# A change to a kernel

A Trainium2 kernel in raw Bass. Each change is traced through the code before it is run; then its result is given, and at the end why.

## The inputs

From the reference program:

~~~python
D_MODEL = 1024
BATCH = 1
SEQ = 256
DEPTH = 2
GRID_W = 64
CTX_LEN = 256
EPS = 1e-6
N_HEADS = 8
Q_LORA = 384
KV_LORA = 256
QK_NOPE = 64
QK_ROPE = 32
V_HEAD = 64
ROPE_BASE = 10000.0
Q_BLOCK = 128
ATTN_SCALE = (QK_NOPE + QK_ROPE) ** -0.5
HY_WIDTH = 512
HY_EMB = 17
HY_FILTER_HIDDEN = 64
HY_DECAY_MIN = -math.log(1e-2) / 1.5
HY_DECAY_MAX = -math.log(1e-2) / 0.3
D_FF = 2816
N_EXPERTS = 8
TOP_K = 2
N_DENSE = (DEPTH + 1) // 2
N_MOE = DEPTH // 2
KV_START = Q_LORA
HY_START = KV_START + KV_LORA + QK_ROPE
GATE_START = HY_START + 3 * HY_WIDTH
IN_COLS = GATE_START + 2 * D_MODEL
DEPTH_2 = 1
CHUNK = 64
LEFT_CHUNKS = 8
BAND = (LEFT_CHUNKS + 1) * CHUNK
ATT_HEADS = 8
ATT_HEAD_DIM = 64
ATT_WIDTH = ATT_HEADS * ATT_HEAD_DIM
MAX_REL = 128
LRU_WIDTH = D_MODEL
LRU_BLOCKS = 16
LRU_BLOCK = LRU_WIDTH // LRU_BLOCKS
CONV_WIDTH = 4
LRU_C = 8.0
N_SUB = 3
PROJ_SIZES = (ATT_WIDTH, ATT_WIDTH, ATT_WIDTH, LRU_WIDTH, LRU_WIDTH, D_MODEL, D_MODEL)
def setup_inputs(seed=0):
    out = dict(first_inputs(seed))
    for name, value in second_inputs(seed + 1).items():
        if name != "x":
            out[name + "_2"] = value
    return out
def setup_inputs(seed=0):
    import zlib
    import numpy as np
    out = dict(_drawn_inputs(seed))
    spreads = {}
    factors = {'ctx': 3.884,
     'norm1_g': 4.102,
     'norm2_g': 16.256,
     'q_norm_g': 8.0,
     'kv_norm_g': 8.0,
     'hy_short_b': 5.704,
     'hy_b1': 5.701,
     'hy_b2': 4.954,
     'hy_freq': 8.0,
     'hy_decay': 5.527,
     'final_g': 7.539,
     'norm_post_2': 8.615,
     'conv_b_2': 3.459,
     'lru_ba_2': 59.457,
     'lru_bx_2': 26.516}
    for name, (base, spread) in spreads.items():
        noise = np.random.default_rng([zlib.crc32(name.encode()), seed]).standard_normal(out[name].shape)
        drawn = base * np.exp(spread * noise) if base else spread * noise
        out[name] = __import__('jax').numpy.asarray(drawn.astype(out[name].dtype))
    for name, factor in factors.items():
        out[name] = (out[name] * factor).astype(out[name].dtype)
    return out
~~~

## The kernel

This version passes the check below. Parts that the changes do not touch are left out, as marked.

~~~python
import math
from contextlib import ExitStack
import numpy as np
import concourse.bass as bass
from concourse import mybir
ALU = mybir.AluOpType
ACT = mybir.ActivationFunctionType
AX = mybir.AxisListType
F32 = mybir.dt.float32
F32R = mybir.dt.float32r
U32 = mybir.dt.uint32
P = 128
D = 1024
S = 256
NC = D // P
NH = 8
# ... lines 17 to 23 left out
HALF = DFF // P // 2
# ... lines 25 to 31 left out
MAXREL = 128
# ... lines 33 to 49 left out
def pass_table():
    order = [("X0", 3, "D"), ("X1", 4, "D"), ("S", 5, "A")]
# ... lines 52 to 55 left out
    order += [(f"HT{GB-1}", 3 + (GB - 1) % 2, "D"), ("DA", 6, "A"), ("DB", 7, "D")]
    order += [(f"O{j}", (5, 0, 1, 2)[j], "D") for j in range(4)]
    chunks, ends, step, rank, slot = {}, [], 0, {"A": 0, "D": 0}, 0
    last = {}
    for name, bank, owner in order:
# ... lines 61 to 71 left out
        rank[owner] += 1
        chunks[name] = dict(bank=bank, owner=owner, end=step, rank=rank[owner], before=last.get(bank))
        last[bank] = name
    for c in chunks.values():
        c["wraps"] = c["before"] is None
        if c["wraps"]:
            c["before"] = last[c["bank"]]
    assert len(ends) == PSLOTS
    return chunks, ends, step, rank
# ... lines 81 to 97 left out
class Plan:
    def __init__(self):
        self.c, self.name = [], {}
        self.tiles = 0
        self.steps = 0
        self.slot_end = {}
        self.rank = {"A": 0, "D": 0}
# ... lines 105 to 110 left out
    def chunk(self, name, owner, tiles=0, mod=False):
        if mod:
            self.mod_end += [self.steps + j + 1 for j in range(NC // 2)]
            self.steps += NC // 2 - 1
        t0 = self.tiles
        t1 = t0 + tiles
        for t in range(t0, t1):
            if t % TPS == TPS - 1 and t != t1 - 1:
                self.steps += 1
                self.slot_end[t // TPS] = self.steps
        self.steps += 1
        if tiles and t1 % TPS == 0:
            self.slot_end[t1 // TPS - 1] = self.steps
        self.order += [("split", s) for s in range(-(-t0 // TPS), -(-t1 // TPS))]
        self.tiles = t1
        self.rank[owner] += 1
        self.name[name] = len(self.c)
        self.c.append(dict(name=name, owner=owner, t0=t0, t1=t1, end=self.steps, rank=self.rank[owner]))
        self.complete.append(t1 // TPS)
    def loop(self, name, times):
# ... lines 131 to 135 left out
        self.loops[name] = dict(slot=s0, chunk=len(self.c), step=self.steps, A=self.rank["A"],
                                D=self.rank["D"], half=2 + sum(v["times"] for v in self.loops.values()), times=times)
        for q in range(times):
            for f in range(HALF):
                self.chunk(f"{name}.{q}.g{f}", "A", TPS)
# ... lines 141 to 143 left out
    def passes(self):
        chunks, ends, steps, rank = pass_table()
# ... lines 146 to 149 left out
        assert min(self.rank["A"] - rank["A"], self.rank["D"] - rank["D"]) >= 0
        self.caps.append(s0)
        self.moe = dict(slot=s0, step=self.steps, A=self.rank["A"], D=self.rank["D"], chunks=chunks, ends=ends,
                        per=dict(step=steps, **rank))
        self.steps += steps * PASSES
        for k in "AD":
            self.rank[k] += rank[k] * PASSES
# ... lines 157 to 159 left out
        for i in range(BANKS):
            self.c.append(dict(name=f"drained{i}", owner="D", t0=self.tiles, t1=self.tiles, end=self.steps,
                               rank=self.rank["D"]))
            self.name[f"drained{i}"] = len(self.c) - 1
            self.complete.append(self.tiles // TPS)
    def side(self):
# ... lines 166 to 170 left out
            self.chunk(f"modT{b-1}", "D")
        if b < NMODB:
            self.chunk(f"mod{b}", "A", mod=True)
        self.mods = b + 1
    def __getitem__(self, name):
        return self.c[self.name[name]]
def attention_order(label, tiles):
    items = [(hp, qt, hh) for hp in range(NH // 2) for qt in range(tiles) for hh in range(2)]
    return items
def make_plan():
# ... lines 181 to 194 stand in the diff
    for l in range(2):
        L = f"L{l}"
        p.chunk(f"{L}.n1", "D")
        for i in range(KVC):
            p.chunk(f"{L}.kv{i}", "D", NC)
        p.chunk(f"{L}.kr", "D", NC)
        for i in range(QC):
            p.chunk(f"{L}.q{i}", "D", NC)
        p.chunk(f"{L}.nkv", "D")
        p.chunk(f"{L}.nq", "D")
        for i in range(4):
            p.chunk(f"{L}.uk{i}", "A", KVC)
        for i in range(4):
            p.chunk(f"{L}.uv{i}", "A", 2 * 4 if i == 3 else 0)
# ... lines 209 to 229 left out
        for n in range(NC):
            p.chunk(f"{L}.ga{n}", "A", NC)
            p.chunk(f"{L}.ba{n}", "D", 4)
            p.chunk(f"{L}.gh{n}", "A", NC)
# ... lines 234 to 245 left out
        else:
            for q in range(2):
                for f in range(HALF):
                    p.chunk(f"{L}.ff.{q}.g{f}", "A", NC)
# ... lines 250 to 258 left out
    for j in range(3):
# ... lines 260 to 262 left out
        else:
            for n in range(8):
                p.chunk(f"B.qk{n}", "A", NC)
            for t in range(2):
                p.chunk(f"B.v{t}", "A", 1 if t == 1 else 31)
# ... lines 268 to 270 left out
            for n in range(NC):
                p.chunk(f"B.ra{n}", "A")
                p.chunk(f"B.rx{n}", "A")
            for n in range(NC):
                p.chunk(f"B.yr{n}", "A", NC)
            for n in range(NC):
                p.chunk(f"B.ga{n}", "A", NC)
                p.chunk(f"B.ba{n}", "D", 4)
                p.chunk(f"B.gh{n}", "A", NC)
# ... lines 280 to 284 left out
    p.load_at = {key: g for g, key in enumerate(p.order) if key[0] == "mod" or key[1] < p.moe["slot"]}
# ... lines 286 to 289 left out
def build(nc, io):
# ... lines 291 to 293 left out
    with ExitStack() as ctx:
# ... lines 295 to 313 left out
        small = sb("small", [P, 96])
# ... lines 315 to 319 left out
        def view(at, n, width, dt=F32):
            v = (arena if dt is F32 else rounded)[:, at:at + n * width]
            return v.rearrange("p (n w) -> p n w", n=n)
# ... lines 323 to 332 left out
        pe_step = sem("pe_step")
        act_free = sem("act_free")
        dve_free = sem("dve_free")
        free_of = {"A": act_free, "D": dve_free}
# ... lines 337 to 370 left out
        lru_d = sem("lru_d")
        lru_a = sem("lru_a")
# ... lines 373 to 376 left out
        d_link = sem("d_link")
# ... lines 378 to 392 left out
        def wait_chunk(eng, name):
            eng.wait_ge(pe_step, plan[name]["end"])
        def wait_free(eng, name):
            eng.wait_ge(free_of[plan[name]["owner"]], plan[name]["rank"])
        def bank(name):
            return ps[:, plan.name[name] % BANKS, :]
        def load_no(s):
            return plan.load_at.get(("split", s), NMOD + s)
        def rank_of(eng, name, q, prior=False):
            c = PC[name]
            o = c["owner"]
            eng.wait_ge(free_of[o], q * per[o] + (M[o] + c["rank"] - (per[o] if prior else 0)))
        def pass_chunk(eng, name, q):
            eng.wait_ge(pe_step, q * per["step"] + (M["step"] + PC[name]["end"]))
        def pass_bank(name):
            return ps[:, PC[name]["bank"], :]
# ... lines 409 to 420 left out
        def _(sp):
# ... lines 422 to 427 left out
            first = [k for k in plan.order if k in plan.load_at]
            for g, (kind, i) in enumerate(first):
                if g >= RAW:
                    emptied(first[g - RAW])
# ... lines 432 to 463 left out
        def _(pe):
# ... lines 465 to 472 left out
            def lin(name, mov, T, norm=None):
                begin(name)
                c = plan[name]
                for i, t in enumerate(range(c["t0"], c["t1"])):
# ... lines 477 to 484 left out
                    o = bank(name)[:, 0:T]
# ... lines 486 to 492 left out
            def mean_square(label, sq, n, T):
                begin(label)
                for k in range(n):
                    pe.wait_ge(sq_ready, sq_at(label, k + 1))
                    mm = pe.matmul(bank(label)[:, 0:T], ones, sq[:, k, :], start=(k == 0), stop=(k == n - 1))
                step(mm)
            def mod_block(b):
                begin(f"mod{b}")
                cact = Vv("c3").rearrange("p (k r) -> p k r", k=NC)
                for k in range(NC):
# ... lines 503 to 506 left out
                    mm = pe.matmul(bank(f"mod{b}")[32 * j:32 * j + 32, :], cact[:, k, :],
# ... lines 508 to 511 left out
            def mod_turn(b):
                begin(f"modT{b}")
                wait_free(pe, f"mod{b}")
                for q in range(4):
                    mm = pe.transpose(bank(f"modT{b}")[:, q * P:(q + 1) * P], modrow[:, b % 2, q * P:(q + 1) * P],
                                      ident)
                step(mm)
            mods = [0]
            def side():
                b = mods[0]
                if b > NMODB:
                    return
                if b:
                    mod_turn(b - 1)
# ... lines 526 to 532 stand in the diff
                    begin(f"{l}.S{i}")
                    qa, ka, nk = qk(*items[i])
                    step(pe.matmul(bank(f"{l}.S{i}")[:, 0:nk], qa, ka, start=True, stop=True))
                def turn(i):
                    begin(f"{l}.PT{i}")
# ... lines 538 to 544 stand in the diff
                    hp, qt, hh = items[i]
                    o = f"{l}.O{i//2}"
                    if hh == 0:
                        begin(o)
                    wait_free(pe, f"{l}.PT{i}")
                    nk = qk(*items[i])[2]
                    h = 2 * hp + hh
                    for c in range(nk // P):
                        mm = pe.matmul(bank(o)[64 * hh:64 * hh + 64, 0:P], vt[:, c, h * VH:(h + 1) * VH],
                                       pT[:, i % 2, c * P:(c + 1) * P], start=(c == 0), stop=(c == nk // P - 1),
                                       skip_group_check=True, tile_position=(0, 64 * hh))
# ... lines 556 to 564 stand in the diff
                        out(i - 1)
            def feed_forward(name, T, t0):
                L = plan.loops[name]
                for sem_, key in ((act_free, "A"), (dve_free, "D")):
                    pe.wait_ge(sem_, L[key])
                hid_h = view(FF_AT, HALF, T, F32R)
                hid_l = view(FF_AT + HALF * T, HALF, T, F32R)
                with pe.Fori(0, L["times"]) as q:
                    for c in range(HCHUNKS):
                        owner, rank = ("A", c // 2) if c < 2 * HALF and c % 2 == 0 else \
                            ("D", c // 2 if c < 2 * HALF else c - HALF)
# ... lines 576 to 578 left out
                        elif b < 2 * HALF and b % 2 == 0:
                            pe.wait_ge(act_free, q * HA + (L["A"] + b // 2 + 1))
# ... lines 581 to 585 left out
                        nk = HALF if down else NC
                        for i in range(nk):
# ... lines 588 to 600 left out
                            mm = pe.matmul(o, wl, xh, start=False, stop=(i == nk - 1))
                            if r == TPS - 1 or i == nk - 1:
                                mm.then_inc(pe_step, 1)
                st["step"] = plan[f"{name}.{L['times']-1}.d{NC-1}"]["end"]
            def experts(hrow):
                pe.wait_ge(act_free, M["A"])
# ... lines 607 to 612 left out
                def one(q, expert):
# ... lines 614 to 656 left out
                    for f in range(2 * GB):
# ... lines 658 to 660 left out
                        for j, name in enumerate(("DA", "DB")):
# ... lines 662 to 683 left out
                pe.wait_ge(act_free, M["A"] + PASSES * per["A"])
# ... lines 685 to 689 left out
            for l, q0, T in LAYERS:
# ... lines 691 to 707 left out
                for i in range(4):
                    begin(f"{L}.uv{i}")
                    pe.wait_ge(lo_ready, s + 1)
                    o = bank(f"{L}.uv{i}")
# ... lines 712 to 725 left out
                def qk(hp, qt, hh):
                    h = 2 * hp + hh
                    nk = S if l == 0 and qt < 2 else 2 * S
                    return qT[0:QD, h, qt * P:(qt + 1) * P], kT[0:QD, h, 0:nk], nk
                attention(L, T // P, qk, view(8192, 4, 512), view(15360, 2, 512), view(14336, 2, 512))
# ... lines 731 to 733 left out
                step(pe.matmul(bank(f"f{l}.a")[0:FH, 0:S], arena[0:EMB, fw:fw + 64], arena[0:EMB, fw + 128:fw + 384],
# ... lines 735 to 737 left out
                step(pe.matmul(bank(f"f{l}.b")[0:FH, 0:S], arena[0:FH, fw + 64:fw + 128],
                               arena[0:FH, fw + 384:fw + 640], start=True, stop=True))
                pe.wait_ge(filt_a, 3 * l + 3)
                for t in range(4):
                    begin(f"f{l}.h{t}")
                    step(pe.matmul(bank(f"f{l}.h{t}"), arena[0:FH, fw + 640 + (t // 2) * P:fw + 640 + (t // 2 + 1) * P],
# ... lines 744 to 747 left out
                for c in range(HYC):
                    for t in range(4):
                        mm = pe.matmul(bank(f"f{l}.sum")[:, c:c + 1], ab[:, t, c * P:(c + 1) * P], ones[:, 0:1],
# ... lines 751 to 755 left out
                for f in range(4):
                    begin(f"f{l}.K{f}")
                    o = bank(f"f{l}.K{f}")
# ... lines 759 to 772 left out
                for s in range(T // S):
                    u = (0 if l == 0 else 2) + s
                    pe.wait_ge(z_ready, l + 1)
                    for t in range(2):
                        begin(f"{L}.z{s}{t}")
                        for c in range(HYC):
                            mm = pe.transpose(bank(f"{L}.z{s}{t}")[:, c * P:(c + 1) * P],
# ... lines 780 to 782 left out
                    for f in range(4):
                        begin(f"{L}.Z{s}{f}")
                        for t in range(2):
                            mm = pe.matmul(bank(f"{L}.Z{s}{f}"), Fm[:, t, f * P:(f + 1) * P], zrow[:, t, :],
# ... lines 787 to 789 left out
                    for c in range(HYC):
                        begin(f"{L}.y{s}{c}")
                        for f in range(4):
                            mm = pe.matmul(bank(f"{L}.y{s}{c}")[:, 0:S], Y[:, f, c * P:(c + 1) * P], G[:, f, :],
# ... lines 794 to 809 left out
                if l == 1:
# ... lines 811 to 813 left out
                    for t in range(2):
                        begin(f"route{t}")
                        for k in range(NC):
                            mm = pe.matmul(bank(f"route{t}")[:, 0:NE], h32[:, k, t * P:(t + 1) * P], router[:, k, :],
# ... lines 818 to 820 left out
                    for i in range(4):
                        t, h = divmod(i, 2)
                        begin(f"hr{i}")
                        for k in range(4):
                            mm = pe.transpose(bank(f"hr{i}")[:, k * P:(k + 1) * P],
# ... lines 826 to 830 left out
                    tri, chosen = arena[:, 14592:14720], small[:, 64:80]
                    o = bank("pos")
# ... lines 833 to 855 left out
            for j in range(3):
# ... lines 857 to 859 left out
                else:
                    for n in range(8):
                        lin(f"B.qk{n}", hx, S, "B.pre1" if n == 0 else None)
                    for i in range(2):
                        begin(f"B.v{i}")
                    for k in range(NC):
                        s = plan["B.v0"]["t0"] // TPS + k // 2
                        pe.wait_ge(lo_ready, s + 1)
                        for i in range(2):
                            o = bank(f"B.v{i}")
                            wh, wl = (w[:, s % SPL, (k % 2) * 512:(k % 2 + 1) * 512] for w in (whi, wlo))
                            xh, xl = (x[:, k, S + i * P:S + (i + 1) * P] for x in (hH, hL))
                            pe.matmul(o, xh, wh, start=(k == 0), stop=False)
                            pe.matmul(o, xl, wh, start=False, stop=False)
                            mm = pe.matmul(o, xh, wl, start=False, stop=(k == NC - 1))
                            if (k % 2 == 1 and i == 1) or k == NC - 1:
                                step(mm)
                    qkT = view(2048, 8, S)
                    for n in range(8):
                        wait_free(pe, f"B.qk{n}")
                    for i in range(2):
                        wait_free(pe, f"B.v{i}")
                    def qk(hp, qt, hh):
# ... lines 883 to 889 stand in the diff
                    lw = view(13312, 2 * NC, P)
                    pe.wait_ge(lru_d, 1)
                    pe.wait_ge(blk_in, 32)
                    for n in range(NC):
                        for i, nm in enumerate(("ra", "rx")):
                            begin(f"B.{nm}{n}")
                            step(pe.matmul(bank(f"B.{nm}{n}")[:, 0:S], lw[:, 2 * n + i, :], xc[:, n, :],
                                           start=True, stop=True))
                    for n in range(NC):
                        lin(f"B.yr{n}", hx, S)
# ... lines 900 to 910 stand in the diff
                        lin(f"B.o{n}", hx, S)
                mean_square(f"B.post{j}", view(2048, NC, S), NC, S)
        def splitter(one):
            st = {"s": 0}
            def ahead(name):
                c = plan.name[name]
                done = plan.complete[c - 1] if c else 0
                cap = min(x for x in caps if x >= st["s"])
                for s in range(st["s"], min(cap, max(done + SPL, -(-plan.c[c]["t1"] // TPS)))):
                    one(s)
                    st["s"] = s + 1
            return ahead, st
# ... lines 923 to 929 left out
        def _(act):
# ... lines 931 to 940 left out
            ahead, st = splitter(split_hi)
            def evac(name, *ops):
                ahead(name)
                wait_chunk(act, name)
                for op in ops:
                    ins = op(bank(name))
                ins.then_inc(act_free, 1)
            def square(src, dst, n):
                act.activation(dst[:, n, :], src[:, n, :], ACT.Square).then_inc(sq_ready, 1)
            def root(label, rst):
                ahead(label)
                wait_free(act, label)
                act.activation(rst, rst, ACT.Sqrt).then_inc(std_ready, 1)
            def his(label, n_of, src, dst, shift=None, streams=1):
                for n in range(n_of):
                    act.wait_ge(norm_ready, norm_at(label, n + 1))
                    if shift is None:
                        ins = act.activation(dst(n), src(n), ACT.Copy)
                    for r in range(streams if shift else 0):
                        c = slice(r * S, (r + 1) * S)
                        ins = act.activation(dst(n)[:, c], src(n)[:, c], ACT.Identity, bias=shift(r, n))
                    ins.then_inc(nhi_ready, 1)
# ... lines 963 to 969 stand in the diff
                def exps(i):
                    nk = keys(i)
# ... lines 972 to 978 stand in the diff
                        wait_chunk(act, f"{l}.PT{i-2}")
                    act.activation(pb[:, j, 0:nk], bank(f"{l}.S{i}")[:, 0:nk], ACT.Exp, bias=small[:, j:j + 1],
                                   scale=scale, accum_out=small[:, 2 + j:3 + j]).then_inc(act_free, 1)
                exps(0)
                for i in range(n + 1):
                    if i + 1 < n:
                        exps(i + 1)
                    if i < n:
                        nk = keys(i)
                        wait_chunk(act, f"{l}.PT{i}")
                        if i >= 2:
                            wait_chunk(act, f"{l}.O{(i-2)//2}")
                        act.activation(pT[:, i % 2, 0:nk], bank(f"{l}.PT{i}")[:, 0:nk], ACT.Copy).then_inc(act_free, 1)
                    if i >= 1 and (i - 1) % 2 == 1:
                        hp, qt, _ = items[i - 1]
                        o = f"{l}.O{(i-1)//2}"
                        wait_chunk(act, o)
                        act.activation(oh[:, hp, qt * P:(qt + 1) * P], bank(o)[:, 0:P], ACT.Copy).then_inc(ohi_ready, 1)
            def merge(l, n, T, sga, sgh):
                if n >= 2:
                    wait_free(act, f"{l}.ba{n-2}")
                evac(f"{l}.ga{n}", lambda o: act.activation(sga[:, n % 2, :], o[:, 0:T], ACT.Sigmoid))
                ahead(f"{l}.ba{n}")
                if n >= 2:
                    wait_free(act, f"{l}.bh{n-2}")
                evac(f"{l}.gh{n}", lambda o: act.activation(sgh[:, n % 2, :], o[:, 0:T], ACT.Sigmoid))
                ahead(f"{l}.bh{n}")
# ... lines 1006 to 1046 left out
            def experts():
# ... lines 1048 to 1086 left out
                def skip(q):
                    for sem_, n, base in ((hi_ready, PSLOTS, M["slot"]), (xhi_ready, 2, 0), (act_free, per["A"], M["A"]),
# ... lines 1089 to 1097 left out
            act.activation(e_lam, e_lam, ACT.Exp).then_inc(lam_exp, 1)
            mods = [0]
            def side():
                b = mods[0]
                if b < NMODB:
                    if b >= 2:
                        wait_chunk(act, f"modT{b-2}")
                    if st["s"]:
                        ahead(f"mod{b}")
                    wait_chunk(act, f"mod{b}")
                    act.activation(modrow[:, b % 2, :], bank(f"mod{b}"), ACT.Copy).then_inc(act_free, 1)
# ... lines 1109 to 1111 left out
            for l, q0, T in LAYERS:
# ... lines 1113 to 1119 left out
                for i in range(KVC):
                    ahead(f"{L}.kv{i}")
# ... lines 1122 to 1124 left out
                ahead(f"{L}.kr")
                for i in range(QC):
                    ahead(f"{L}.q{i}")
# ... lines 1128 to 1137 left out
                for i in range(4):
                    evac(f"{L}.uk{i}",
# ... lines 1140 to 1142 left out
                for i in range(4):
                    evac(f"{L}.uv{i}", lambda o: act.activation(view(8192, 4, 512)[:, i, :], o, ACT.Copy))
                for h in range(NH):
                    ahead(f"{L}.uq{h}")
                attention(L, T // P, SCALE, view(10240, 4, T, F32R))
                ahead(f"f{l}.a")
                act.wait_ge(filt_d, 5 * l + 1)
                for t in range(2):
                    ins = act.activation(view(8192, 2, 1024)[:, t, :], arena[:, 15360:16384], ACT.Exp,
                                         scale=C("negt", t, t + 1))
                ins.then_inc(filt_a, 1)
                for i, at in enumerate((384, 640)):
# ... lines 1155 to 1157 left out
                for c in range(HYC):
                    for v in range(3):
                        ahead(f"{L}.hy{c}{v}")
                        wait_chunk(act, f"{L}.hy{c}{v}")
                    side()
                ahead(f"{L}.z00")
# ... lines 1164 to 1173 left out
                for n in range(NC):
                    ahead(f"{L}.o{n}")
# ... lines 1176 to 1179 left out
                ahead(f"{L}.n2")
# ... lines 1181 to 1185 left out
                if l == 1:
                    act.wait_ge(comb_ready, 1)
                    act.activation(small[:, 18:20], small[:, 16:18], ACT.Sigmoid)
                    act.activation(small[:, 20:22], small[:, 16:18], ACT.Sigmoid, scale=-1.0).then_inc(gates_ready, 1)
                    experts()
                else:
# ... lines 1192 to 1197 left out
                    for q in range(2):
                        for f in range(HALF):
                            if f >= 2:
                                wait_free(act, f"{L}.ff.{q}.u{f-2}")
                            evac(f"{L}.ff.{q}.g{f}", lambda o: act.activation(sg[:, f % 2, :], o[:, 0:T], ACT.Silu))
                            ahead(f"{L}.ff.{q}.u{f}")
# ... lines 1204 to 1207 left out
                        for n in range(NC):
                            ahead(f"{L}.ff.{q}.d{n}")
# ... lines 1210 to 1217 left out
                    ahead("L1.n1")
# ... lines 1219 to 1224 left out
            for j in range(3):
# ... lines 1226 to 1236 left out
                else:
                    for n in range(8):
                        evac(f"B.qk{n}", lambda o: act.activation(view(2048, 8, S)[:, n, :], o[:, 0:S], ACT.Copy))
                    for i in range(2):
                        evac(f"B.v{i}", lambda o: act.activation(view(4096, 2, 512)[:, i, :], o, ACT.Copy))
                    attention("B", 2, SCALE2, view(5120, 4, S, F32R))
                    for n in range(NC):
                        ahead(f"B.xr{n}")
                        wait_chunk(act, f"B.xr{n}")
                    for n in range(NC):
                        for at, nm, bn in ((7168, "ra", "ba"), (9216, "rx", "bx")):
                            evac(f"B.{nm}{n}", lambda o: act.activation(
                                view(at, NC, S)[:, n, :], o[:, 0:S], ACT.Sigmoid, bias=Vv(bn, n, n + 1)))
# ... lines 1250 to 1259 stand in the diff
                    for n in range(NC):
                        merge("B", n, S, view(15360, 2, S), view(15872, 2, S))
                    act.wait_ge(m_ready, 3)
                    act.activation(hH[:, :, S:2 * S], view(13312, NC, S), ACT.Copy).then_inc(mhi_ready, 1)
                    for n in range(NC):
                        ahead(f"B.o{n}")
                        if n:
                            wait_free(act, f"B.o{n-1}")
                            square(view(0, NC, S), view(2048, NC, S), n - 1)
                        wait_chunk(act, f"B.o{n}")
                    ahead("B.post1")
# ... lines 1271 to 1274 left out
        def _(dve):
            chain = [0]
            def link(ins):
                chain[0] += 1
                ins.then_inc(d_link, 1)
                dve.wait_ge(d_link, chain[0])
# ... lines 1281 to 1284 left out
            ahead, st = splitter(split_lo)
            def evac(name, *ops):
                ahead(name)
                wait_chunk(dve, name)
                for i, op in enumerate(ops):
                    ins = op(bank(name))
                    if i < len(ops) - 1:
                        link(ins)
                ins.then_inc(dve_free, 1)
# ... lines 1294 to 1296 left out
            def variance(label, dim, T, rst):
                evac(label, lambda o: dve.tensor_scalar(rst, o[:, 0:T], 1.0 / dim, EPS, ALU.mult, ALU.add))
# ... lines 1299 to 1329 left out
            def rope(name, T, at, dst, head, rest):
# ... lines 1331 to 1333 left out
                ahead(name)
                wait_chunk(dve, name)
                o = bank(name)
                if rest:
                    dve.tensor_copy(dst[0:64, head, :], o[0:64, 0:T])
                dve.tensor_tensor(ta, o[64:96, 0:T], C("cos")[64:96, w], ALU.mult)
                dve.tensor_tensor(tb, o[96:128, 0:T], C("sin")[96:128, w], ALU.mult).then_inc(dve_free, 1)
                wait_free(dve, name)
                dve.tensor_tensor(dst[64:96, head, :], ta, tb, ALU.add).then_inc(rope_ready, 1)
                dve.wait_ge(rope_ready, at)
            def attention(l, tiles, scale, oh, ol):
# ... lines 1345 to 1351 stand in the diff
                def maxima(i):
                    hp, qt, hh = items[i]
                    nk, j = keys(i), i % 2
# ... lines 1355 to 1368 stand in the diff
                def probs(i):
                    j = i % 2
                    if B:
                        dve.wait_ge(exp_ready, i + 1)
# ... lines 1373 to 1386 stand in the diff
                        dve.wait_ge(ohi_ready, (ATTN[l] + i) // 2)
                        c = slice(qt * P, (qt + 1) * P)
                        dve.tensor_tensor(ol[:, hp, c], bank(o)[:, 0:P], oh[:, hp, c].bitcast(F32), ALU.subtract)\
                           .then_inc(dve_free, 1)
            def sine_argument(name, l, i, at, tmp):
                x, k = arena[0:FH, 16384 + at:16384 + at + S], arena[0:FH, 16384 + tmp:16384 + tmp + S]
                evac(name, lambda o: dve.tensor_scalar(x, o[0:FH, 0:S], Vv(f"fb{i}{l}")[0:FH, :], Vv(f"freq{l}")[0:FH, :],
                                                       ALU.add, ALU.mult))
                wait_free(dve, name)
                big = 1.5 * 2 ** 23
                link(dve.tensor_scalar(k, x, 1 / (2 * math.pi), big, ALU.mult, ALU.add))
# ... lines 1398 to 1402 left out
            def merge(l, n, T, sga, sgh, mg, tmp, last):
                ahead(f"{l}.ga{n}")
                wait_free(dve, f"{l}.ga{n}")
                evac(f"{l}.ba{n}", lambda o: dve.tensor_tensor(mg[:, n, :], sga[:, n % 2, :], o[:, 0:T], ALU.mult))
                ahead(f"{l}.gh{n}")
                wait_free(dve, f"{l}.gh{n}")
                evac(f"{l}.bh{n}", lambda o: dve.tensor_tensor(tmp, sgh[:, n % 2, :], o[:, 0:T], ALU.mult))
# ... lines 1410 to 1418 left out
            def feed_forward(name, T, gate, acc, streams):
# ... lines 1420 to 1424 left out
                def turn(q):
# ... lines 1426 to 1431 left out
                    def mul(f):
                        c = plan.c[L["chunk"] + 2 * f + 1]
                        dve.wait_ge(act_free, q * HA + (L["A"] + f + 1))
# ... lines 1435 to 1463 left out
            def route(hf):
                lg, top = small[:, 24:32], small[:, 32:40]
                cmb, chosen, before = small[:, 40:56], small[:, 64:80], small[:, 80:96]
                for t in range(2):
                    evac(f"route{t}", lambda o: dve.tensor_copy(lg, o[:, 0:NE]))
# ... lines 1469 to 1471 left out
                    link(dve.tensor_copy(small[:, 12 + 2 * t:14 + 2 * t], idx[:, 0:2]))
                    ins = dve.tensor_tensor(small[:, 16 + t:17 + t], top[:, 0:1], top[:, 1:2], ALU.subtract)
# ... lines 1474 to 1478 left out
                for t in range(2):
                    i0, i1 = small[:, 12 + 2 * t:13 + 2 * t], small[:, 13 + 2 * t:14 + 2 * t]
# ... lines 1481 to 1483 left out
                    link(dve.tensor_scalar(lg, lg, small[:, 18 + t:19 + t], None, ALU.mult))
                    link(dve.scalar_tensor_tensor(out=cmb[:, 8 * t:8 * t + 8], in0=top, scalar=small[:, 20 + t:21 + t],
                                                  in1=lg, op0=ALU.mult, op1=ALU.add))
                dve.tensor_copy(small[:, 22:23], small[:, 21:22]).then_inc(comb_ready, 1)
                hrow = arena[:, 2048:4096].rearrange("p (i w) -> p i w", i=4)
                for i in range(4):
                    evac(f"hr{i}", lambda o: dve.tensor_copy(hrow[:, i, :], o))
                cnt = small[:, 24:32]
                evac("pos", lambda o: dve.tensor_copy(before, o[:, 0:16]), lambda o: dve.tensor_copy(cnt, o[:, 16:24]))
# ... lines 1493 to 1499 left out
                over, upto, one = cnt, small[:, 32:40], small[:, 56:64]
# ... lines 1501 to 1582 left out
            def side():
                b = mods[0] - 1
                if 0 <= b < NMODB:
                    if st["s"]:
                        ahead(f"modT{b}")
                    wait_chunk(dve, f"modT{b}")
                    o = bank(f"modT{b}").rearrange("p (q j r) -> p q r j", q=4, j=4)
# ... lines 1590 to 1633 left out
            for l, q0, T in LAYERS:
# ... lines 1635 to 1640 left out
                for i in range(KVC):
                    evac(f"{L}.kv{i}", lambda o: dve.tensor_copy(pkv[:, i, :], o))
# ... lines 1643 to 1648 left out
                for i in range(QC):
                    evac(f"{L}.q{i}", lambda o: dve.tensor_copy(pq[:, i, :], o[:, 0:T]))
# ... lines 1651 to 1659 left out
                for i in range(4):
                    ahead(f"{L}.uk{i}")
                for i in range(4):
                    ahead(f"{L}.uv{i}")
# ... lines 1664 to 1666 left out
                attention(L, T // P, SCALE, oh, ol)
# ... lines 1668 to 1674 left out
                for t in range(4):
                    evac(f"f{l}.h{t}", lambda o: dve.scalar_tensor_tensor(
# ... lines 1677 to 1680 left out
                evac(f"f{l}.sum", lambda o: dve.reciprocal(small[:, 8:12], o[:, 0:HYC]))
# ... lines 1682 to 1685 left out
                for f in range(4):
                    evac(f"f{l}.K{f}", lambda o: dve.tensor_copy(KF[:, f, :], o))
                zT, x0 = view(0, HYC, T), view(2048, HYC, T)
                U = view(16384, 2, T)
                for c in range(HYC):
                    for v in range(3):
# ... lines 1692 to 1697 left out
                        evac(f"{L}.hy{c}{v}",
# ... lines 1699 to 1714 left out
                for s in range(T // S):
                    u = (0 if l == 0 else 2) + s
                    for t in range(2):
                        evac(f"{L}.z{s}{t}", lambda o: dve.tensor_copy(zrow[:, t, :], o))
                    for f in range(4):
                        evac(f"{L}.Z{s}{f}", lambda o: dve.tensor_copy(Z[:, f, :], o))
# ... lines 1721 to 1732 left out
                    for c in range(HYC):
                        zc, xc = zT[:, c, s * S:(s + 1) * S], x0[:, c, s * S:(s + 1) * S]
                        link(dve.tensor_scalar(tmp[:, 0, :], zc, Vv(f"hb{l}", c, c + 1), None, ALU.mult))
                        evac(f"{L}.y{s}{c}", lambda o: dve.scalar_tensor_tensor(
                            out=tmp[:, 1, :], in0=o[:, 0:S], scalar=small[:, 8 + c:9 + c], in1=tmp[:, 0, :],
# ... lines 1738 to 1758 left out
                for n in range(NC):
                    ops = []
                    ahead(f"{L}.o{n}")
                    wait_chunk(dve, f"{L}.o{n}")
                    for s in range(T // S):
                        r = 1 if l == 1 else s
                        xv = xs[:, n, q0 + s * S:q0 + (s + 1) * S]
                        ins = dve.scalar_tensor_tensor(out=xv, in0=bank(f"{L}.o{n}")[:, s * S:(s + 1) * S],
# ... lines 1767 to 1779 left out
                for q in range(2):
                    for f in range(HALF):
                        ahead(f"{L}.ff.{q}.g{f}")
# ... lines 1783 to 1785 left out
                        evac(f"{L}.ff.{q}.u{f}",
                             lambda o: dve.tensor_tensor(h32[:, f % 2, :], sg[:, f % 2, :], o[:, 0:T], ALU.mult))
                        side()
                    for n in range(NC):
                        ahead(f"{L}.ff.{q}.d{n}")
                        wait_chunk(dve, f"{L}.ff.{q}.d{n}")
                        for s in range(2):
                            xv = xs[:, n, s * S:(s + 1) * S]
                            ins = dve.scalar_tensor_tensor(out=xv, in0=bank(f"{L}.ff.{q}.d{n}")[:, s * S:(s + 1) * S],
# ... lines 1795 to 1805 left out
            fh = view(0, NC, S)
            for j in range(3):
                norm(f"B.pre{j}", D, S, arena[:, 4096:4096 + S], NC, xl, lambda r, n: dv[:, 7 + j, n:n + 1],
                     lambda r, n: mod_at(96 + 24 * j + n, 2), lambda n: fh[:, n, :], lambda n: hL[:, n, S:2 * S],
                     lambda n: hH[:, n, S:2 * S])
                if j != 1:
                    dve.wait_ge(nlo_ready, split_at(f"B.pre{j}", NC))
                    link(dve.memset(fh, 0.0))
                    feed_forward(f"B.ff{j}", S, lambda r, n: 1.0, lambda n: fh[:, n, :], 1)
                else:
                    for n in range(8):
                        ahead(f"B.qk{n}")
                    for i in range(2):
                        ahead(f"B.v{i}")
                    dve.wait_ge(blk_in, 32)
                    attention("B", 2, SCALE2, view(5120, 4, S, F32R), view(6144, 4, S, F32R))
                    xc = view(2048, NC, S)
                    for n in range(NC):
# ... lines 1824 to 1828 left out
                        evac(f"B.xr{n}",
                             lambda o: dve.tensor_scalar(xc[:, n, :], o[:, 0:S], w[3], Vv("cb", n, n + 1), ALU.mult,
                                                         ALU.add), tap(1), tap(2), tap(3))
                    wait_free(dve, f"B.xr{NC-1}")
                    link(dve.tensor_copy(small[:, 90:91], small[:, 8:9]))
                    dve.tensor_copy(small[:, 91:92], small[:, 8:9]).then_inc(lru_d, 1)
                    for n in range(NC):
                        ahead(f"B.ra{n}")
                        ahead(f"B.rx{n}")
                    rr, ii, aa, th = view(7168, NC, S), view(9216, NC, S), view(11264, NC, S), view(15360, NC, S)
                    wait_free(dve, f"B.rx{NC-1}")
                    for n in range(NC):
                        ins = dve.tensor_scalar(rr[:, n, :], rr[:, n, :], dv[:, 13, n:n + 1], None, ALU.mult)
                    ins.then_inc(lru_d, 1)
# ... lines 1843 to 1861 stand in the diff
                    mg = view(13312, NC, S)
                    for n in range(NC):
                        merge("B", n, S, view(15360, 2, S), view(15872, 2, S), mg, arena[:, 16384:16384 + S],
                              n == NC - 1)
                    merged_low(3, hH[:, :, S:2 * S], hL[:, :, S:2 * S], mg)
                    for n in range(NC):
                        evac(f"B.o{n}", lambda o: dve.tensor_copy(fh[:, n, :], o[:, 0:S]))
                rst, t32 = arena[:, 4096:4096 + S], view(2048, NC, S)
                variance(f"B.post{j}", D, S, rst)
                dve.wait_ge(std_ready, NORMS.index(f"B.post{j}") + 1)
                link(dve.reciprocal(rst, rst))
                for n in range(NC):
                    link(dve.scalar_tensor_tensor(out=t32[:, n, :], in0=fh[:, n, :], scalar=dv[:, 10 + j, n:n + 1],
# ... lines 1875 to 1877 left out
            dve.tensor_copy(small[:, 92:93], small[:, 8:9]).then_inc(out_ready, 1)
        @block.gpsimd
        def _(pool):
# ... lines 1881 to 1904 left out
            pool.dma_start(arena[:, 9216:13312], io["bias"]).then_inc(blk_in, 16)
# ... lines 1906 to 1958 left out
def _lay_out(i):
    f = lambda n: np.asarray(i[n], np.float32)
    tiles = []
# ... lines 1962 to 2047 left out
    for r, n in enumerate(("c_ctx", "c", "c_2")):
# ... lines 2049 to 2052 left out
    bias = f("rel_bias_2")[0][:, np.clip(q, -MAXREL, MAXREL) + MAXREL]
    bias = bias.reshape(NH, 2, P, S).transpose(2, 1, 0, 3).reshape(P, -1)
    lru = np.zeros((P, NC, 2, P), np.float32)
    for j, n in enumerate(("lru_wa_2", "lru_wx_2")):
# ... lines 2057 to 2060 left out
    return {
# ... lines 2062 to 2066 left out
        "bias": np.ascontiguousarray(bias), "lru": lru.reshape(P, -1),
# ... lines 2068 to 2078 left out
~~~

## The check

Each version is built for the chip and then run in the instruction-level simulator with its race detector on. The run must end, and the outputs must be finite and agree with the reference within bounds. A version can fail by a data race, a semaphore race, a deadlock, NaN or inf, wrong values, a read of memory that it has not written, or a refusal by the build. The simulator fills memory that was never written with NaN and refuses most reads of bytes that still belong to an earlier tile.

## Change 1, to the kernel above

~~~diff
--- before.py
+++ after.py
@@ -181,14 +181,20 @@
     p = Plan()
     def attn(l, tiles):
         n = len(attention_order(l, tiles))
-        p.chunk(f"{l}.S0", "D" if l == "B" else "A")
+        for i in range(2):
+            p.chunk(f"{l}.S{i}", "D" if l == "B" else "A")
         for i in range(n + 1):
-            if i + 1 < n:
-                p.chunk(f"{l}.S{i+1}", "D" if l == "B" else "A")
+            if i + 2 < n:
+                p.chunk(f"{l}.S{i+2}", "D" if l == "B" else "A")
             if i < n:
                 p.chunk(f"{l}.PT{i}", "A")
             if i >= 1 and (i - 1) % 2 == 1:
                 p.chunk(f"{l}.O{(i-1)//2}", "D")
+        if l != "B":
+            names = ["S0"] + [x for i in range(n) for x in ([f"S{i+1}"] if i + 1 < n else []) + [f"PT{i}"]]
+            first = p[f"{l}.S0"]["rank"]
+            for k, x in enumerate(names):
+                p[f"{l}.{x}"]["rank"] = first + k
     for b in range(FIRST_MOD):
         p.side()
     p.side()
@@ -526,7 +532,7 @@
                 if b < NMODB:
                     mod_block(b)
                 mods[0] += 1
-            def attention(l, tiles, qk, vt, pT, pv_rows):
+            def attention(l, tiles, qk, vt, pT, pv_rows, bufs=2):
                 items = attention_order(l, tiles)
                 n = len(items)
                 def scores(i):
@@ -538,7 +544,7 @@
                     pe.wait_ge(prob_ready, ATTN[l] + i + 1)
                     nk = qk(*items[i])[2]
                     for c in range(nk // P):
-                        mm = pe.transpose(bank(f"{l}.PT{i}")[:, c * P:(c + 1) * P], pv_rows[:, i % 2, c * P:(c + 1) * P],
+                        mm = pe.transpose(bank(f"{l}.PT{i}")[:, c * P:(c + 1) * P], pv_rows[:, i % bufs, c * P:(c + 1) * P],
                                           ident)
                     step(mm)
                 def out(i):
@@ -556,9 +562,10 @@
                     if hh == 1:
                         step(mm)
                 scores(0)
+                scores(1)
                 for i in range(n + 1):
-                    if i + 1 < n:
-                        scores(i + 1)
+                    if i + 2 < n:
+                        scores(i + 2)
                     if i < n:
                         turn(i)
                     if i >= 1:
@@ -883,7 +890,7 @@
                         nk = (qt + 1) * P
                         r = slice(64 * hh, 64 * hh + 64)
                         return qkT[r, hp, qt * P:(qt + 1) * P], qkT[r, 4 + hp, 0:nk], nk
-                    attention("B", 2, qk, view(4096, 2, 512), view(8192, 2, S), view(7168, 2, S))
+                    attention("B", 2, qk, view(4096, 2, 512), view(8192, 2, S), view(7168, 4, S), 4)
                     for n in range(NC):
                         lin(f"B.xr{n}", hx, S)
                     xc = view(2048, NC, S)
@@ -900,11 +907,11 @@
                     oh, ol = view(5120, 4, S, F32R), view(6144, 4, S, F32R)
                     yh, yl = view(2048, NC, S, F32R), view(7168, NC, S, F32R)
                     wait_free(pe, "B.O7")
-                    pe.wait_ge(lru_d, 6)
                     for n in range(NC):
                         lin(f"B.ga{n}", hx, S)
                         lin(f"B.ba{n}", lambda k: (oh[:, k, :], ol[:, k, :]), S)
                         lin(f"B.gh{n}", hx, S)
+                        pe.wait_ge(lru_d, 6)
                         lin(f"B.bh{n}", lambda k: (yh[:, k, :], yl[:, k, :]), S)
                     pe.wait_ge(mlo_ready, 3)
                     for n in range(NC):
@@ -963,7 +970,7 @@
             def attention(l, tiles, scale, oh):
                 items = attention_order(l, tiles)
                 n = len(items)
-                pb = view(7168, 2, S) if l == "B" else view(14336, 2, 512)
+                pb = view(7168, 4, S) if l == "B" else view(14336, 2, 512)
                 pT = view(8192, 2, S) if l == "B" else view(15360, 2, 512)
                 def keys(i):
                     return (items[i][1] + 1) * P if l == "B" else S if l == "L0" and items[i][1] < 2 else 2 * S
@@ -972,7 +979,7 @@
                     j = i % 2
                     act.wait_ge(nmax_ready, ATTN[l] + i + 1)
                     if l == "B":
-                        act.activation(pb[:, j, 0:nk], pb[:, j, 0:nk], ACT.Exp, bias=small[:, j:j + 1],
+                        act.activation(pb[:, i % 4, 0:nk], pb[:, i % 4, 0:nk], ACT.Exp, bias=small[:, j:j + 1],
                                        accum_out=small[:, 2 + j:3 + j]).then_inc(exp_ready, 1)
                         return
                     if i >= 2:
@@ -1250,10 +1257,11 @@
                     act.wait_ge(lru_d, 2)
                     act.activation(view(11264, NC, S), view(7168, NC, S), ACT.Exp)
                     act.activation(view(15360, NC, S), view(7168, NC, S), ACT.Tanh).then_inc(lru_a, 1)
-                    act.wait_ge(lru_d, 3)
-                    act.activation(view(7168, NC, S), view(7168, NC, S), ACT.Sqrt).then_inc(lru_a, 1)
                     for n in range(NC):
-                        evac(f"B.yr{n}", lambda o: act.activation(view(15360, NC, S)[:, n, :], o[:, 0:S],
+                        if n == 3:
+                            act.wait_ge(lru_d, 3)
+                            act.activation(view(7168, NC, S), view(7168, NC, S), ACT.Sqrt).then_inc(lru_a, 1)
+                        evac(f"B.yr{n}", lambda o: act.activation(view(0, NC, S)[:, n, :], o[:, 0:S],
                                                                   ACT.Gelu_apprx_tanh))
                     act.wait_ge(lru_d, 5)
                     act.activation(view(2048, NC, S, F32R), view(11264, NC, S), ACT.Copy).then_inc(lru_a, 1)
@@ -1345,7 +1353,7 @@
                 items = attention_order(l, tiles)
                 n = len(items)
                 B = l == "B"
-                pb = view(7168, 2, S) if B else view(14336, 2, 512)
+                pb = view(7168, 4, S) if B else view(14336, 2, 512)
                 bias = view(9216, 16, S)
                 def keys(i):
                     return (items[i][1] + 1) * P if B else S if l == "L0" and items[i][1] < 2 else 2 * S
@@ -1355,14 +1363,14 @@
                     wait_chunk(dve, f"{l}.S{i}")
                     s = bank(f"{l}.S{i}")[:, 0:nk]
                     if B:
-                        if i >= 2:
-                            wait_chunk(dve, f"B.PT{i-2}")
-                        dve.scalar_tensor_tensor(out=pb[:, j, 0:nk], in0=s, scalar=scale,
+                        if i >= 4:
+                            wait_chunk(dve, f"B.PT{i-4}")
+                        dve.scalar_tensor_tensor(out=pb[:, i % 4, 0:nk], in0=s, scalar=scale,
                                                  in1=bias[:, qt * NH + 2 * hp + hh, 0:nk], op0=ALU.mult, op1=ALU.add)\
                            .then_inc(dve_free, 1)
                         wait_free(dve, f"B.S{i}")
-                        link(dve.memset(pb[0:64, j, nk - 64:nk], -3.4028234663852886e38))
-                        s = pb[:, j, 0:nk]
+                        link(dve.memset(pb[0:64, i % 4, nk - 64:nk], -3.4028234663852886e38))
+                        s = pb[:, i % 4, 0:nk]
                     link(dve.tensor_reduce(small[:, 4 + j:5 + j], s, AX.X, ALU.max))
                     dve.tensor_scalar(small[:, j:j + 1], small[:, 4 + j:5 + j], -1.0 if B else -scale, None, ALU.mult)\
                        .then_inc(nmax_ready, 1)
@@ -1373,14 +1381,16 @@
                     else:
                         wait_free(dve, f"{l}.S{i}")
                     link(dve.reciprocal(small[:, 6 + j:7 + j], small[:, 2 + j:3 + j]))
-                    dve.tensor_scalar(pb[:, j, 0:keys(i)], pb[:, j, 0:keys(i)], small[:, 6 + j:7 + j], None, ALU.mult)\
+                    b = i % (4 if B else 2)
+                    dve.tensor_scalar(pb[:, b, 0:keys(i)], pb[:, b, 0:keys(i)], small[:, 6 + j:7 + j], None, ALU.mult)\
                        .then_inc(prob_ready, 1)
                 maxima(0)
+                maxima(1)
                 for i in range(n + 1):
                     if i < n:
                         probs(i)
-                    if i + 1 < n:
-                        maxima(i + 1)
+                    if i + 2 < n:
+                        maxima(i + 2)
                     if i >= 1 and (i - 1) % 2 == 1:
                         hp, qt, _ = items[i - 1]
                         o = f"{l}.O{(i-1)//2}"
@@ -1843,19 +1853,22 @@
                     link(dve.tensor_tensor(ii, ii, xc, ALU.mult))
                     dve.wait_ge(lru_a, 1)
                     link(dve.tensor_scalar(rr, th, -1.0, 1.0, ALU.mult, ALU.add))
+                    ahead("B.yr0")
                     link(dve.reciprocal(rr, rr))
+                    ahead("B.yr1")
                     link(dve.tensor_tensor(rr, rr, th, ALU.mult))
+                    ahead("B.yr2")
                     dve.tensor_scalar(rr, rr, -2.0, 0.0, ALU.mult, ALU.max).then_inc(lru_d, 1)
                     dve.wait_ge(lru_a, 2)
                     link(dve.tensor_tensor(rr, rr, ii, ALU.mult))
                     for n in range(NC):
+                        if n >= 3:
+                            ahead(f"B.yr{n}")
                         ins = dve.tensor_tensor_scan(ii[:, n, :], aa[:, n, :], rr[:, n, :], 0.0, ALU.mult, ALU.add)
                     ins.then_inc(lru_d, 1)
                     dve.wait_ge(lru_d, 4)
-                    for n in range(NC):
-                        ahead(f"B.yr{n}")
-                        wait_free(dve, f"B.yr{n}")
-                    dve.tensor_tensor(aa, ii, th, ALU.mult).then_inc(lru_d, 1)
+                    wait_free(dve, f"B.yr{NC-1}")
+                    dve.tensor_tensor(aa, ii, fh, ALU.mult).then_inc(lru_d, 1)
                     dve.wait_ge(lru_a, 3)
                     dve.tensor_tensor(view(7168, NC, S, F32R), aa, view(2048, NC, S, F32R).bitcast(F32),
                                       ALU.subtract).then_inc(lru_d, 1)
~~~

### Trace

1. Hunks in order.
   - make_plan `attn`: S1 is planned up front and S{i+2} ahead of PT{i}. For non-B labels the "A" ranks of S and PT are rewritten.
   - PE `attention`: takes `bufs`; `turn` reads `pv_rows[:, i % bufs]`; scores run two ahead.
   - PE B call: `view(7168, 4, S)`, 4.
   - PE merge: `pe.wait_ge(lru_d, 6)` moves to before bh.
   - ACT: B's pb has four slots. Sqrt comes after yr0..yr2, and Gelu goes to `view(0, NC, S)`.
   - DVE: pb slots are i % 4, the wait is PT{i-4}, and maxima run two ahead.
   - DVE LRU: the `ahead("B.yr…")` calls are spread out; the product reads `fh`; only yr7's free is awaited.

2. Do PE steps match the plan? The plan gives S0 S1 | S2 PT0 | S3 PT1 | S4 PT2 O0 | S5 PT3 | S6 PT4 O1. PE runs scores(0), scores(1), then scores(i+2), turn(i), out(i-1), and steps an O only when hh == 1. O0 therefore steps at trip 2, after turn(2). At the end for n=16: trip 13 has S15 PT13, trip 14 has PT14 O6, trip 15 has PT15, trip 16 has O7. The `end` values agree.

3. Do the frees match the ranks outside B? ACT runs exps(0), then exps(i+1), PT(i): S0 S1 PT0 S2 PT1 … PT(n-1). The rewritten `names` list is exactly that, from S0's rank upward. No other A chunk lies between, since O is "D", so the same set of numbers is permuted. `wait_free(dve, f"{l}.S{i}")` in `probs` and `wait_free(pe, f"{l}.PT{i}")` in `out` therefore name the right increments.

4. In B, S and O are both "D". The plan's D order is S0 S1 S2 S3 S4 O0 S5 S6 O1. DVE does maxima(0), maxima(1), then maxima(i+2) and O at even i: S2 (trip 0), S3 (1), S4 then O0 (2), S5 (3), S6 then O1 (4). These are equal. PT ranks on "A" go PT0, PT1, …, and ACT's B `exps` increments exp_ready, not act_free.

5. Can bank reuse stall? `bank` is index % BANKS; the body of `begin` is left out, and BANKS is 6. Local indices are S4=6, PT2=7, O0=8, S5=9, PT3=10, S6=11, O1=13, S7=14, S8=16. Six back:
   - O0, opened at trip 1, falls on S2, freed by exps(2) at ACT trip 1, or in B by maxima(2) at DVE trip 0.
   - S7 at PE trip 5 falls on O0, freed by DVE at trip 2.
   - S8 at trip 6 falls on PT3, freed by ACT at trip 3.
   - O7 (39), opened at trip 15, falls on O5 (33), freed by DVE at trip 12.

   Each is freed by work that needs only earlier PE trips.

6. Is there a cycle among the engines? DVE trip i needs exps(i) from ACT trip i-1, then S{i+2} from PE trip i, which comes before turn(i). exps(i) needs maxima(i) from DVE trip i-2 and, outside B, PT{i-2} from PE trip i-2. turn(i-2) needs probs(i-2). All edges point backward. ACT's PT copy waits for O{(i-2)//2}; at i=2 that is O0, which PE issues at trip 2 using PT1's copy, already done. No cycle.

7. The `small` columns are still two deep while maxima run two ahead; is one overwritten early? maxima(2) writes column 0 after probs(0), which waited for exp 0, the reader of column 0. The sum column 2+j is rewritten by exps(2), which waits for nmax 3; that follows probs(0)'s linked reciprocal on DVE. Column 6+j is written and read by DVE alone, with `link`'s waits between. Two slots suffice.

8. pb slots. Outside B, pb stays at two on all engines: default `bufs=2`, `b = i % 2`, and exps(i) waits PT{i-2}. In B, ACT, DVE and PE all use i % 4. maxima(4) rewrites slot 0 after `wait_chunk(dve, f"B.PT{i-4}")`, its last reader.

   The new bytes are columns 7680 to 8192. The neighbours are ol 6144–7168, pT 8192–8704 and bias from 9216, so no printed buffer overlaps. Earlier users of the arena precede B.qk, whose results order the engines. Later, ra2 and ra3 write there after ACT waited for O7.

9. LRU on ACT: Gelu now writes columns 0–2048. Does that cover live data? That is `fh`, the norm output, whose split halves are in hH and hL. Its readers finish before PE finishes B.qk0, and ACT has passed those chunks and lru_d 2. The next writer is B.o's evacuation on DVE, after the product. `th` now keeps the tanh until DVE's reads end at lru_d 3; sga at 15360 is written after ACT's wait for lru_d 5.

10. Can the yr evacuations before Sqrt deadlock? ACT needs PE's yr0..yr2, so DVE must have split those weights before it blocks on lru_a 2. DVE calls ahead for yr0, yr1 and yr2 before the op that raises lru_d to 3, hence before that wait. In the other direction, DVE's lo splits need ACT's hi splits, and ACT makes those in `evac(f"B.yr{n}")` right after Tanh, which is what DVE waited for (lru_a 1). At yr1, a slot may need PE to finish yr0's slot; yr0's weights are split by then and its bank predecessor is an rx or ra chunk freed by ACT. At n=3 ACT waits lru_d 3, runs Sqrt (lru_a 2), then does yr3. DVE multiplies, scans 0 to 2, then calls ahead(yr3), whose hi half ACT supplies after Sqrt. ahead continues to yr7, so `wait_free(dve, f"B.yr{NC-1}")` is reachable. The bodies of split_hi and split_lo are left out; the printed ranges are the same for both engines, so neither runs away from the other.

11. Does dropping the yr0..yr6 waits lose order? ACT increments act_free in queue order, strict FIFO, and yr7 carries the highest rank, so all eight Gelus are covered. The Trainium skill's Vector engine page warns that same-engine reads after writes need a wait: the product's read of `ii` follows `dve.wait_ge(lru_d, 4)` on the last scan, and the rr ops remain linked.

12. With the lru_d 6 wait moved, ga, ba and gh run earlier. ga and gh read hH/hL, which are rewritten only after m_ready 3. ba reads oh/ol (5120–7168), covered by `wait_free(pe, "B.O7")`; the LRU writes 2048–4096 and from 7168 up. ga0, ba0 and gh0 fall on the banks of yr2, yr3 and yr4, freed by ACT. bh still has its wait before `lin`, and lru_d totals 6 as before (1, 2, max, scan, product, subtract). lru_a totals 3.

13. Operands: Gelu PSUM to fp32 SBUF on ACT, and a DVE product with all operands spanning 128 partitions, so both inputs start at partition 0. Legal.

14. Weighing: no fault found. The riskiest new access is Gelu writing `fh` while DVE is still in the LRU chain; it is closed by the norm having been consumed before B.qk0 ends and by `wait_free(dve, f"B.yr{NC-1}")` ahead of the product. The doubt that remains is in the unseen `begin` and splitter bodies. The forecast is a pass.

Verdict before the run: it passes the check (chance of passing: 89 in 100).

### Result

The version passed the check.

## Why change 1 passed

A near version failed with a data race:

~~~text
RaceCondition: Single-core race (core 0)
READ(small) without proper synchronization with prior op WRITE(small) which is Activation instruction #76, but this READ is only synchronized with Activation instructions through #75.
Prior Instruction I-13479 : ACT Activation wait:S[pe_step]>=55 out=[dt.float32@arena_set+14336:[[17408, 128], [1, 256]], dt.float32@small_set+2:[[96, 128], [1, 1]]] in=[dt.float32@ps_set:[[4096, 128], [1, 256]], dt.float32@small_set:[[96, 128], [1, 1]], 0.10206207261596575, 0] func=ActivationFunctionType.Exp  update:S[act_free]++1
[cut]
~~~

From that version to this one:

~~~diff
--- before.py
+++ after.py
@@ -191,4 +191,9 @@
             if i >= 1 and (i - 1) % 2 == 1:
                 p.chunk(f"{l}.O{(i-1)//2}", "D")
+        if l != "B":
+            names = ["S0"] + [x for i in range(n) for x in ([f"S{i+1}"] if i + 1 < n else []) + [f"PT{i}"]]
+            first = p[f"{l}.S0"]["rank"]
+            for k, x in enumerate(names):
+                p[f"{l}.{x}"]["rank"] = first + k
     for b in range(FIRST_MOD):
         p.side()
~~~

The easiest thing to break was the count that orders a DVE read of `small` after ACT's Exp outside B. The plan now lists S0 S1 S2 PT0 S3 PT1, but ACT still runs `exps(0)`, then `exps(i + 1)` and the PT copy: S0 S1 PT0 S2 PT1 S3. With plan ranks, `wait_free(dve, f"{l}.S{i}")` for S2 asks for S0's rank plus 2, which ACT reaches with PT0's copy, one increment before S2's Exp. Every later S up to n-1 is one short in the same way.

The near version lacks exactly the rank block, and its message fits. The prior write is an Exp with scale 0.10206, so not B, whose output includes `small_set+2`, the accumulator column for even i. The reader is synchronized through #75, not #76. The reading instruction is cut; it is likely `dve.reciprocal(small[:, 6 + j:7 + j], small[:, 2 + j:3 + j])`, first at i=2.

`p[f"{l}.{x}"]["rank"] = first + k` restores ACT's order. B needs no rewrite: there DVE frees S and O in plan order, ACT frees the PTs, and `exp_ready` orders the sum. The rule that a count which orders a read after its producer must not be reached by an increment ahead of the producer comes from the code and the message.

The trace in hindsight. The forecast was right. Step 3 decided it: it matched `names` to ACT's order and to the `wait_free` in `probs`; the rank block that holds `names` is what the near version lacks. Step 14 nevertheless ranked the Gelu write as riskiest.

Step 12 is false in "the LRU writes 2048–4096 and from 7168 up": Gelu also writes 0–2048, as step 9 says. The conclusion stands, since oh and ol occupy 5120–7168.

Steps 5 and 10 rest on the left-out `begin` and split bodies; step 8's earlier arena users are also partly unseen. The pass settles for the simulator that none of these deadlocks or races; it settles nothing about the chip.

To carry over. When a change reorders chunks in a plan whose ranks become semaphore thresholds, list the order in which the freeing engine really increments and compare it with the ranks, chunk by chunk. One swapped pair lets a wait pass one increment early.
